# A change to a kernel

A Trainium2 kernel in raw Bass. Each change is traced through the code before it is run; then its result is given, and at the end why.

## The inputs

From the reference program:

~~~python
D_MODEL = 1024
BATCH = 1
SEQ = 1024
DEPTH = 2
N_EVEN = (DEPTH + 1) // 2
N_ODD = DEPTH // 2
LRU_WIDTH = 512
LRU_BLOCKS = 8
LRU_BLOCK = LRU_WIDTH // LRU_BLOCKS
LRU_CONV = 4
LRU_C = 8.0
MLA_HEADS = 8
Q_LORA = 256
KV_LORA = 128
QK_NOPE = 64
QK_ROPE = 32
V_HEAD = 64
ROPE_THETA = 10000.0
Q_BLOCK = 128
EVEN_IN = 2 * LRU_WIDTH + Q_LORA + KV_LORA + QK_ROPE
EVEN_MIX = LRU_WIDTH + MLA_HEADS * V_HEAD
M_HEADS = 4
M_QK = 128
M_V = 256
M_CHUNK = 64
GATE_CAP = 15.0
ODD_IN = 2 * M_HEADS * M_QK + 2 * M_HEADS * M_V + 2 * M_HEADS
ODD_MIX = M_HEADS * M_V
D_FF = 2816
FFN_CONV = 3
EPS = 1e-6
kernel_name = "hybrid_rglru_mla_mlstm_convffn"
~~~

The reference program's inputs, by name, type and shape:

~~~text
x: float32 [1, 1024, 1024]
positions: int32 [1, 1024]
e_norm_g: float32 [1, 1024]
e_w_in: float32 [1, 1024, 1440]
e_lru_conv_w: float32 [1, 4, 512]
e_lru_conv_b: float32 [1, 512]
e_lru_w_a: float32 [1, 8, 64, 64]
e_lru_b_a: float32 [1, 8, 64]
e_lru_w_x: float32 [1, 8, 64, 64]
e_lru_b_x: float32 [1, 8, 64]
e_lru_lambda: float32 [1, 512]
e_q_norm_g: float32 [1, 256]
e_w_qb: float32 [1, 256, 768]
e_kv_norm_g: float32 [1, 128]
e_w_kvb: float32 [1, 128, 1024]
e_w_out: float32 [1, 1024, 1024]
o_norm_g: float32 [1, 1024]
o_w_in: float32 [1, 1024, 3080]
o_b_igate: float32 [1, 4]
o_b_fgate: float32 [1, 4]
o_out_norm_g: float32 [1, 1024]
o_w_out: float32 [1, 1024, 1024]
f_norm_g: float32 [2, 1024]
f_w_up: float32 [2, 1024, 5632]
f_conv_w: float32 [2, 3, 5632]
f_conv_b: float32 [2, 5632]
f_w_down: float32 [2, 2816, 1024]
final_norm_g: float32 [1024]
~~~

## The kernel

This version passes the check below. Parts that the changes do not touch are left out, as marked.

~~~python
from contextlib import ExitStack
import numpy as np
import concourse.bass as bass
from concourse import mybir
ALU = mybir.AluOpType
ACT = mybir.ActivationFunctionType
F32 = mybir.dt.float32
F32R = mybir.dt.float32r
I32 = mybir.dt.int32
AX_X = mybir.AxisListType.X
P = 128
D = 1024
S = 1024
HALF = 512
KT = D // P
TT = S // P
EPS = 1e-6
LRU_W = 512
LRU_T = LRU_W // P
# ... lines 20 to 22 left out
NOPE, ROPE, VH = 64, 32, 64
QK = NOPE + ROPE
# ... lines 25 to 27 left out
GATE_CAP = 15.0
D_FF = 2816
FT = D_FF // P
FG = FT // 2
RING = 4
STAGE = 2
T_L0_OUT = 2 * LRU_T + 4
T_FFN0 = T_L0_OUT + KT
T_L1 = T_FFN0 + 3 * FT
T_L1_V = T_L1 + 2 * MH
T_L1_O = T_L1_V + 8
T_L1_OUT = T_L1_O + KT
T_FFN1 = T_L1_OUT + KT
# ... lines 41 to 48 left out
NPAR = _n
C_ID, C_ONE, C_TRI, C_MASKQ, C_MASKS, C_ROPE = 0, P, 2 * P, 3 * P, 4 * P, 5 * P
# ... lines 51 to 60 left out
        self.eng, self.sem, self.n, self.shift = eng, sem, 0, 0
    def link(self, ins):
        ins.then_inc(self.sem, 1)
        self.n += 1
        self.eng.wait_ge(self.sem, self.shift + self.n)
    def add(self, ins):
        ins.then_inc(self.sem, 1)
        self.n += 1
        return self.n
# ... lines 70 to 77 left out
def build(nc, wt, xt, pos, par, con, wqb, wkvb, wlru, wg, spill, out, upto=4):
    with ExitStack() as ctx:
# ... lines 80 to 82 left out
        def sem(name):
            if name not in sems:
                sems[name] = ctx.enter_context(nc.semaphore(name))
            return sems[name]
# ... lines 87 to 89 left out
        KB = 1024
# ... lines 91 to 97 left out
        ahi = at("ahi", 40 * KB, [P, KT, S], F32R)
        alo = at("alo", 72 * KB, [P, KT, S], F32R)
# ... lines 100 to 102 left out
        pars = at("pars", c0, [P, NPAR])
# ... lines 104 to 108 left out
        sq = at("sq", nw, [P, 2, S])
        xnf = at("xnf", nw + 8 * KB, [P, 2, S])
        acc = at("acc", nw + 16 * KB, [P, S])
        diag = at("diag", nw + 16 * KB, [P, S])
        sqb = at("sqb", sh, [P, 2, S])
        diagb = at("diagb", sh + 8 * KB, [P, S])
        hT = at("hT", sh, [P, KT, S])
# ... lines 116 to 132 left out
        lat = at("lat", x0, [P, 3, S])
# ... lines 134 to 141 left out
        hid_hi = at("hid_hi", sh + 32 * KB, [P, 2, S], F32R)
        hid_lo = at("hid_lo", sh + 40 * KB, [P, 2, S], F32R)
        upg = at("upg", sh + 48 * KB, [P, S + 2])
        upv = at("upv", sh + 52 * KB + 32, [P, S + 2])
        cvg = at("cvg", sh + 56 * KB + 64, [P, S])
        cvv = at("cvv", sh + 60 * KB + 64, [P, S])
# ... lines 148 to 178 left out
        ident = cons[:, C_ID:C_ID + P]
        ones = cons[:, C_ONE:C_ONE + P]
# ... lines 181 to 183 left out
        std, rstd = small[:, 0:8], small[:, 8:16]
        eps = small[:, 16:17]
# ... lines 186 to 189 left out
        one_col = ones[:, 0:1]
# ... lines 191 to 195 left out
            return [(a, min(4, qt + 1 - a)) for a in range(0, qt + 1, 4)]
# ... lines 197 to 205 stand in the diff
        def _(sp):
            sp.dma_start(cons[:], con).then_inc(sem("const_in"), 16)
            sp.dma_start(pars[:], par).then_inc(sem("const_in"), 16)
            def load(t, n, round_):
                if n is not None:
                    sp.wait_ge(w_ready, n)
                sp.dma_start(stage[:, round_, :], wt[bass.ds(t * P, P), :]).then_inc(w_landed[round_], 16)
            for t in range(STAGE):
                load(t, None, t)
# ... lines 215 to 224 stand in the diff
                slot, st = r % RING, r % STAGE
                pool.wait_ge(w_landed[st], landed)
                if used is not None:
# ... lines 228 to 231 left out
                nc.gpsimd.tensor_tensor(wlo[:, slot, :], stage[:, st, :], whi[:, slot, :].bitcast(F32),
                                        ALU.subtract).then_inc(w_ready, 1)
# ... lines 234 to 236 left out
            with pool.Fori(1, TILES // RING) as i:
                for r in range(RING):
                    split(r, (i * (RING // STAGE) + r // STAGE + 1) * 16, i * RING + r + 1,
# ... lines 240 to 335 stand in the diff
            return ps[:, bank:bank + 2, :].rearrange("p a b -> p (a b)")
        def product3(bank, wcols, slot, rhs_k, k_first, k_last, tok):
            hi, lo = whi[:, slot, wcols], wlo[:, slot, wcols]
# ... lines 339 to 341 left out
        def m_tile(pe, t, slot, banks, evac=None, xn=None):
            pe.wait_ge(w_ready, t + 1)
            for s in range(2):
                if evac is not None:
                    evac(s)
                for k in range(KT):
                    if xn is not None:
                        xn(k, s)
                    mm = product3(ps[:, banks[s], :], slice(k * P, (k + 1) * P), slot,
# ... lines 351 to 378 stand in the diff
                                          (hid_hi[:, j, :], hid_lo[:, j, :]), j == 0, j == 1,
                                          slice(s * HALF, (s + 1) * HALF))
                            if n == 2 * KT - 1:
# ... lines 382 to 387 stand in the diff
                if not last:
# ... lines 389 to 400 stand in the diff
                n -= max(0, min(t, b) - a)
            for f in (T_FFN0, T_FFN1):
# ... lines 403 to 405 left out
        def act_mlp(act, ch, L, t0):
            hb = half_base(t0)
            def evac(n, t, gv, first=False):
                buf = upg if gv == 0 else upv
                if not first:
                    act.wait_ge(sem(L + "conv"), n * 2 + gv - 1)
                for s in range(2):
# ... lines 413 to 416 left out
                    nc.scalar.copy(buf[:, 2 + s * HALF:2 + (s + 1) * HALF],
                                   ps[:, 2 * gv + s, :]).then_inc(sem(L + "up_read"), 1)
            def finish(n, j, down=None):
                act.wait_ge(sem(L + "conv"), n * 2 + 2)
                nc.scalar.activation(cvg[:, :], cvg[:, :], ACT.Silu).then_inc(sem(L + "silu"), 1)
                act.wait_ge(sem(L + "prod"), n + 1)
                if down is not None:
                    act.wait_ge(w_used, down)
                nc.scalar.copy(hid_hi[:, j, :], cvv[:, :]).then_inc(sem(L + "hid_hi"), 1)
# ... lines 426 to 432 stand in the diff
                    finish(g * 2 + 2, 0, down=t + 6)
            for gv in range(2):
                evac(0, t0, gv, first=True)
# ... lines 436 to 439 left out
        def dve_mlp(dve, ch, L, t0, layer, next_norm):
            col = _cols[f"conv{layer}"]
            def conv_step(n, gv, i):
                def w(i):
                    return pars[:, bass.ds(n * 8 + (col + gv * 4 + i), 1)]
                src, dst = (upg, cvg) if gv == 0 else (upv, cvv)
                if i == 0:
                    dve.wait_ge(sem(L + "up_read"), n * 4 + 2 * gv + 2)
# ... lines 448 to 453 left out
                                                   op0=ALU.mult, op1=ALU.add).then_inc(sem(L + "conv"), 1)
            def conv(n, gv):
                for i in range(3):
                    conv_step(n, gv, i)
            def prod(n):
                dve.wait_ge(sem(L + "silu"), n + 1)
                nc.vector.tensor_tensor(cvv[:, :], cvg[:, :], cvv[:, :], ALU.mult).then_inc(sem(L + "prod"), 1)
            def lo(n, j):
                dve.wait_ge(sem(L + "hid_hi"), n + 1)
# ... lines 463 to 472 stand in the diff
                            dve.wait_ge(w_used, t_last + 1)
                        h = hT[:, m, s * HALF:(s + 1) * HALF]
                        nc.vector.tensor_tensor(h, h, ps[:, 4 + n % 4, :], ALU.add).then_inc(sem(L + "added"), 1)
# ... lines 476 to 487 stand in the diff
                    between = {n + 1: lambda n=n: conv_step(g * 2 + 2, 1, n) for n in range(3)}
                    between[7] = lambda: prod(g * 2 + 2)
                add(g, t + (3 if last else 5), last, between)
                if not last:
                    lo(g * 2 + 2, 0)
            dve.sem_inc(sem(L + "added"), 4)
# ... lines 494 to 504 left out
        def m_tiles(pe, t0, count, read, ready):
            with pe.Fori(0, count // 4) as i:
                for b in range(4):
# ... lines 508 to 514 stand in the diff
                for s in range(2):
                    if s == 0:
                        dve.wait_ge(half_done, hb + m + 1)
                    else:
# ... lines 519 to 533 stand in the diff
                    t = i * 4 + 2 * jj
                    m_tile(pe, t, 2 * jj, (0, 1), lambda s: pe.wait_ge(sem("xr_read"), j * 2 + 1),
                           lambda k, s: pe.wait_ge(sem("norm_ready"), s * KT + k + 1))
# ... lines 537 to 547 left out
            pe.wait_ge(sem("xr_read"), 2 * LRU_T + 1)
# ... lines 549 to 560 stand in the diff
            for c in range(TT):
# ... lines 562 to 565 left out
            def project(h, par, part):
# ... lines 567 to 571 left out
                if part < 2:
                    for k in range(2):
                        mm = nc.tensor.matmul(ps[:, 0, :], wh[:, par, k * P:(k + 1) * P], lat[:, k, tok],
# ... lines 575 to 648 left out
            head_pair(HEADS // 2 - 1, last=True)
# ... lines 650 to 658 stand in the diff
                    for k in range(KT):
                        wk, tok = slice(k * P, (k + 1) * P), slice(s * HALF, (s + 1) * HALF)
                        nc.tensor.matmul(ps[:, 4 + s, :], wghi[:, wk], ahi[:, k, tok], start=(k == 0), stop=False)
                        nc.tensor.matmul(ps[:, 4 + s, :], wghi[:, wk], alo[:, k, tok], start=False, stop=False)
                        mm = nc.tensor.matmul(ps[:, 4 + s, :], wglo[:, wk], ahi[:, k, tok], start=False,
                                              stop=(k == KT - 1))
                    mm.then_inc(sem("g_mm"), 1)
            def gates_turn():
                pe.wait_ge(sem("g_in"), 1)
                for c in range(TT):
                    mm = nc.tensor.transpose(ps[:, 6, c * 8:(c + 1) * 8], grow[:, c * P:(c + 1) * P], ident[0:8, 0:8])
# ... lines 670 to 689 left out
            def gates_stabilisers():
                pe.wait_ge(sem("g_MT"), 1)
# ... lines 692 to 698 stand in the diff
                    t = T_L1 + 2 * h + qk
                    m_tile(pe, t, t % RING, (2 * qk, 2 * qk + 1),
# ... lines 701 to 766 left out
            def chunk_turn(c):
                for b in range(2):
# ... lines 769 to 772 left out
                    for i in range(4):
                        h, e = 2 * b + i // 2, i % 2
                        mm = nc.tensor.transpose(ps[:, 7, i * P:(i + 1) * P], mhn[:, h, e * P:(e + 1) * P], ident)
# ... lines 776 to 785 left out
            chunk_turn(TT - 1)
# ... lines 787 to 795 stand in the diff
            for name in ("xr_read", "gelu", "lru_r", "lru_i", "probs"):
# ... lines 797 to 810 stand in the diff
            def lru_par(j, n):
                return pars[:, bass.ds(j * 8 + (_cols["lru"] + n), 1)]
# ... lines 813 to 815 left out
            nc.scalar.activation(tab[64:128, :], lat[64:128, 1, :], ACT.Sin,
                                 scale=cons[64:128, C_ROPE + 3:C_ROPE + 4]).then_inc(sem("tab_ready"), 1)
            with act.Fori(0, LRU_T // 2) as i:
                for jj in range(2):
# ... lines 820 to 839 left out
                    nc.scalar.activation(lc[:, :], lr[:, :], ACT.Exp,
                                         scale=small[:, bass.ds(j + 80, 1)]).then_inc(sem("lru_a"), 1)
                    act.wait_ge(sem("lru_a"), j + 1)
                    nc.scalar.activation(lr[:, :], lr[:, :], ACT.Tanh,
                                         scale=small[:, bass.ds(j + 20, 1)]).then_inc(sem("lru_u"), 1)
                    act.wait_ge(sem("lru_u"), j + 1)
                    nc.scalar.activation(ls[:, :], lr[:, :], ACT.Sqrt).then_inc(sem("lru_sq"), 1)
# ... lines 847 to 850 left out
            def latent(n, t, banks):
                act.wait_ge(w_used, t + 1)
# ... lines 853 to 864 stand in the diff
                nc.scalar.copy(ahi[:, j, :], ylru[:, j, :]).then_inc(sem("lru_hi"), 1)
            for c in range(TT):
                act.wait_ge(sem("v_mm"), c + 1)
                nc.scalar.copy(vtok[:, c, :], ps[:, 2 + c % 2, :]).then_inc(sem("v_read"), 1)
# ... lines 869 to 924 left out
            head_pair(HEADS // 2 - 1, last=True)
# ... lines 926 to 941 stand in the diff
            hb = half_base(T_L1)
            def head_part(h, qk):
                for s in range(2):
                    if s == 0:
                        act.wait_ge(half_done, hb + 2 * h + qk + 1)
                    else:
                        act.wait_ge(w_used, T_L1 + 2 * h + qk + 1)
# ... lines 949 to 1023 left out
            act.wait_ge(w_used, T_L1_OUT)
            for m in range(KT):
                act.wait_ge(sem("y_gated"), 2 * m + 2)
                nc.scalar.copy(ahi[:, m, :].rearrange("p (c t) -> p c t", c=TT),
                               vaug[:, :, m // 2, (m % 2) * P:(m % 2 + 1) * P]).then_inc(sem("L1hi"), 1)
# ... lines 1029 to 1041 stand in the diff
            for name in ("ylru", "xc_ready", "y_read", "o_read"):
                dve.sem_inc(sem(name), 1)
            nc.vector.memset(eps, EPS).then_inc(sem("eps_set"), 1)
            dve.sem_inc(sem("L0res"), 4)
# ... lines 1046 to 1055 left out
            ch.link(nc.vector.tensor_scalar(ang, posf, rc(0), None, ALU.mult))
# ... lines 1057 to 1063 stand in the diff
                elif k == 4:
# ... lines 1065 to 1071 stand in the diff
            ch.link(nc.vector.tensor_tensor(l1, l1, l2, ALU.mult))
# ... lines 1073 to 1084 left out
            with dve.Fori(0, LRU_T // 2) as i:
                ch.enter(i, 2 * 7)
                for jj in range(2):
# ... lines 1088 to 1106 left out
                    ch.link(nc.vector.tensor_tensor_scan(y, lc[:, :], ls[:, :], 0.0, ALU.mult, ALU.add))
                    dve.wait_ge(sem("gelu"), j + 1 + 1)
# ... lines 1109 to 1115 stand in the diff
            dve.wait_ge(w_used, T_L0_OUT)
            dve.wait_ge(sem("tab_ready"), 1)
            a32, b32 = slice(NOPE, QK), slice(QK, P)
            kr = spread_banks(6)
# ... lines 1120 to 1126 stand in the diff
                                               ).then_inc(sem("q_normed"), 1)
            for j in range(LRU_T):
                dve.wait_ge(sem("lru_hi"), j + 1)
                nc.vector.tensor_tensor(alo[:, j, :], ylru[:, j, :], ahi[:, j, :].bitcast(F32),
                                        ALU.subtract).then_inc(sem("lru_split"), 1)
# ... lines 1132 to 1186 left out
            with dve.Fori(0, HEADS // 2 - 1) as p:
                ch.enter(p, 36)
# ... lines 1189 to 1200 stand in the diff
            nc.vector.tensor_tensor(gz, ps[:, 6, 0:8 * TT], pcol("gate_b", 0, 8 * TT), ALU.add
# ... lines 1202 to 1204 left out
            nc.vector.scalar_tensor_tensor(out=ga.rearrange("p (c g) -> p c g", c=TT), in0=tv[:, :, 0:MH],
                                           scalar=GATE_CAP, in1=ps[:, 5, 0:32].rearrange("p (c g) -> p c g", c=TT),
                                           op0=ALU.mult, op1=ALU.add).then_inc(sem("g_a"), 1)
# ... lines 1208 to 1310 left out
            for m in range(KT):
                dve.wait_ge(sem("L1hi"), m + 1)
                nc.vector.tensor_tensor(alo[:, m, :].rearrange("p (c t) -> p c t", c=TT),
# ... lines 1314 to 1327 stand in the diff
def _mlp_tiles(up, down):
    def ups(f):
        return [_m_tile(up, slice(f * P, (f + 1) * P)), _m_tile(up, slice(D_FF + f * P, D_FF + (f + 1) * P))]
    tiles = ups(0)
# ... lines 1332 to 1342 left out
    tiles = []
# ... lines 1344 to 1348 left out
    half = ROPE // 2
# ... lines 1350 to 1400 left out
        parts = [columns(r[g * D_FF:(g + 1) * D_FF]) for g in range(2) for r in rows]
# ... lines 1402 to 1415 left out
    xt = np.ascontiguousarray(a["x"][0].T)
# ... lines 1417 to 1427 left out
~~~

## The check

Each version is built for the chip and then run in the instruction-level simulator with its race detector on. The run must end, and the outputs must be finite and agree with the reference within bounds. A version can fail by a data race, a semaphore race, a deadlock, NaN or inf, wrong values, a read of memory that it has not written, or a refusal by the build. The simulator fills memory that was never written with NaN and refuses most reads of bytes that still belong to an earlier tile. The race detector takes semaphore waits and drains, with what follows from them, as order. Queue order serves between TensorE's matmuls and transposes, except in the row-tile case below; on another engine it does not order a compute instruction's write after an earlier compute instruction's read, whatever the distance. It also counts as data races, when nothing orders them, two engines on one PSUM bank and 32-partition quadrant, reads included; two matmuls from different row tiles of one tiling mode into one bank and quadrant; and two Pool instructions in which different Q7 cores both read or both write the same 16 partitions, the cores being counted from each operand's start partition. A wait on an engine's compute instruction covers its earlier compute instructions. Most reads of SBUF or PSUM bytes last written under another tensor's name are refused, padding included.

## Change 1, to the kernel above

~~~diff
--- before.py
+++ after.py
@@ -197,9 +197,11 @@
         def pcol(name, i, n=1):
             return pars[:, _cols[name] + i:_cols[name] + i + n]
         ps = psum("ps", [P, 8, HALF])
+        all_tokens = [slice(s * HALF, (s + 1) * HALF) for s in range(2)]
         w_landed = [sem(f"w_landed{n}") for n in range(STAGE)]
         w_hi, w_ready, w_used = sem("w_hi"), sem("w_ready"), sem("w_used")
         x_in = [sem(f"x_in{k}") for k in range(KT)]
+        x_second = [sem(f"x_second{k}") for k in range(KT)]
         half_done = sem("half_done")
         block = ctx.enter_context(nc.Block())
         @block.sync
@@ -215,10 +217,12 @@
             with sp.Fori(1, TILES // STAGE) as i:
                 for r in range(STAGE):
                     load(i * STAGE + r, (i - 1) * STAGE + r + 1, r)
-            for k in range(KT):
-                sp.wait_ge(sem("fin_ready"), k + 1)
-                sp.dma_start(out[k * P:(k + 1) * P, :], hT[:, k, :]).then_inc(sem("out_done"), 16)
-            sp.wait_ge(sem("out_done"), 16 * KT)
+            for s in range(2):
+                for k in range(KT):
+                    sp.wait_ge(sem("fin_ready"), s * KT + k + 1)
+                    sp.dma_start(out[k * P:(k + 1) * P, all_tokens[s]], hT[:, k, all_tokens[s]]
+                                 ).then_inc(sem("out_done"), 16)
+            sp.wait_ge(sem("out_done"), 16 * 2 * KT)
         @block.gpsimd
         def _(pool):
             def split(r, landed, hi_count, used):
@@ -240,96 +244,100 @@
                           (i - 1) * RING + r + 1)
         norms = ["n0", "nk", "nq", "F0n", "n1", "F1n", "nf"]
         small_norms = {"nk": 1, "nq": 2}
-        halves_first = ("n0",)
-        def pieces(name):
-            if name in halves_first:
-                return [(k, slice(s * HALF, (s + 1) * HALF)) for s in range(2) for k in range(KT)]
-            return [(k, slice(0, S)) for k in range(KT)]
+        norm_banks = {"n0": (6, 7), "nk": (0, 1), "nq": (4, 5), "F0n": (6, 7), "n1": (1, 4), "F1n": (6, 7),
+                      "nf": (1, 4)}
+        tile_by_tile = ("nk", "nq", "F0n", "F1n")
+        def units(name):
+            tiles = small_norms.get(name, KT)
+            if name in tile_by_tile:
+                return [(k, s) for k in range(tiles) for s in range(2)]
+            return [(k, s) for s in range(2) for k in range(tiles)]
         def nbase(name, kind):
             before = norms[:norms.index(name)]
             wide = [n for n in before if n not in small_norms]
-            if kind == "sq":
-                return sum(small_norms.get(n, KT + 1) for n in before)
-            if kind == "acc":
-                return (KT - 2) * len(wide)
-            if kind == "mean":
-                return len(before)
-            if kind in ("diag", "bc"):
-                return 2 * len(before)
-            return sum(len(pieces(n)) for n in wide)
-        def pe_mean(pe, name, bank, squares, dg):
-            tiles = small_norms.get(name)
-            def add(src, first, last, c):
-                return nc.tensor.matmul(ps[:, bank, c:c + 1], src[:, c * P:(c + 1) * P], one_col,
-                                        start=first and c == 0, stop=last, skip_group_check=True)
-            if tiles is None:
-                pe.wait_ge(sem("norm_acc"), nbase(name, "acc") + KT - 2)
-                for c in range(TT):
-                    add(acc, True, False, c)
-                for s in range(2):
-                    pe.wait_ge(sem("norm_sq"), nbase(name, "sq") + KT + s)
-                    for c in range(4 * s, 4 * s + 4):
-                        mm = add(squares[:, 1, :], False, True, c)
+            return {"sq": sum(len(units(n)) for n in before), "acc": 2 * (KT - 2) * len(wide),
+                    "half": 2 * len(before), "piece": 2 * KT * len(wide)}[kind]
+        def sq_count(name, k, s):
+            return nbase(name, "sq") + units(name).index((k, s)) + 1
+        def acc_count(name, k, s):
+            return nbase(name, "acc") + [u for u in units(name) if 1 <= u[0] <= KT - 2].index((k, s)) + 1
+        def pe_sums(pe, name, s, squares):
+            bank = norm_banks[name][s]
+            def add(src, first, last):
+                for c in range(4):
+                    mm = nc.tensor.matmul(ps[:, bank, c:c + 1], src[:, (4 * s + c) * P:(4 * s + c + 1) * P], one_col,
+                                          start=first and c == 0, stop=last, skip_group_check=True)
+                return mm
+            if name in small_norms:
+                for k in range(small_norms[name]):
+                    pe.wait_ge(sem("norm_sq"), sq_count(name, k, s))
+                    mm = add(squares[:, k, :], k == 0, k == small_norms[name] - 1)
             else:
-                for k in range(tiles):
-                    pe.wait_ge(sem("norm_sq"), nbase(name, "sq") + k + 1)
-                    for c in range(TT):
-                        mm = add(squares[:, k, :], k == 0, k == tiles - 1, c)
+                pe.wait_ge(sem("norm_acc"), acc_count(name, KT - 2, s))
+                add(acc, True, False)
+                pe.wait_ge(sem("norm_sq"), sq_count(name, KT - 1, s))
+                mm = add(squares[:, (KT - 1) % 2, :], False, True)
             mm.then_inc(sem("norm_mean"), 1)
-            for s in range(2):
-                pe.wait_ge(sem("norm_diag"), nbase(name, "diag") + s + 1)
-                nc.tensor.matmul(ps[:, bank + s, :], ones, dg[:, s * HALF:(s + 1) * HALF],
-                                 start=True, stop=True).then_inc(sem("norm_bc"), 1)
-        def act_squares(act, name, src, squares, ready=None):
-            tiles = small_norms.get(name)
-            scale = float(tiles or KT) ** -0.5 * float(P) ** -0.5
-            for k in range(tiles or KT):
-                if ready is not None:
-                    ready(k)
-                if k >= 2:
-                    act.wait_ge(sem("norm_acc"), nbase(name, "acc") + max(1, k - 2))
-                parts = 2 if tiles is None and k == KT - 1 else 1
-                for s in range(parts):
-                    tok = slice(s * S // parts, (s + 1) * S // parts)
-                    nc.scalar.activation(squares[:, k % 2, tok], src(k)[:, tok], ACT.Square,
-                                         scale=scale).then_inc(sem("norm_sq"), 1)
-        def act_std(act, name, bank):
-            act.wait_ge(sem("norm_mean"), nbase(name, "mean") + 1)
-            nc.scalar.activation(std, ps[:, bank, 0:TT], ACT.Sqrt, bias=eps).then_inc(sem("norm_std"), 1)
-        def act_round(act, name):
-            for n, (k, tok) in enumerate(pieces(name)):
-                act.wait_ge(sem("norm_xn"), nbase(name, "xn") + n + 1)
-                nc.scalar.copy(ahi[:, k, tok], xnf[:, n % 2, 0:tok.stop - tok.start]).then_inc(sem("norm_hi"), 1)
-        def dve_accumulate(dve, name, k):
-            dve.wait_ge(sem("norm_sq"), nbase(name, "sq") + k + 1)
+        def pe_spread(pe, name, s, dg):
+            pe.wait_ge(sem("norm_diag"), nbase(name, "half") + s + 1)
+            nc.tensor.matmul(ps[:, norm_banks[name][s], :], ones, dg[:, all_tokens[s]],
+                             start=True, stop=True).then_inc(sem("norm_bc"), 1)
+        def act_square(act, name, k, s, src, squares):
+            scale = float(small_norms.get(name, KT)) ** -0.5 * float(P) ** -0.5
             if k >= 2:
-                dve.wait_ge(sem("norm_acc"), nbase(name, "acc") + k - 1)
-            nc.vector.tensor_tensor(acc[:, :], sq[:, 0, :] if k == 1 else acc[:, :], sq[:, k % 2, :],
-                                    ALU.add).then_inc(sem("norm_acc"), 1)
-        def dve_factor(dve, ch, name, dg):
-            dve.wait_ge(sem("norm_std"), nbase(name, "mean") + 1)
-            ch.link(nc.vector.reciprocal(rstd, std))
-            for s in range(2):
-                nc.vector.tensor_tensor(dg[:, s * HALF:(s + 1) * HALF].rearrange("p (c t) -> p c t", c=4),
-                                        ident.unsqueeze(1).to_broadcast([P, 4, P]),
-                                        rstd[:, 4 * s:4 * s + 4].unsqueeze(2).to_broadcast([P, 4, P]),
-                                        ALU.mult).then_inc(sem("norm_diag"), 1)
-            dve.wait_ge(sem("norm_bc"), nbase(name, "bc") + 2)
-        def dve_norm(dve, ch, name, gain, bank):
-            dve_factor(dve, ch, name, diag)
-            work = pieces(name)
+                act.wait_ge(sem("norm_acc"), acc_count(name, max(1, k - 2), s))
+            nc.scalar.activation(squares[:, k % 2, all_tokens[s]], src[:, all_tokens[s]], ACT.Square,
+                                 scale=scale).then_inc(sem("norm_sq"), 1)
+        def act_std(act, name, s):
+            act.wait_ge(sem("norm_mean"), nbase(name, "half") + s + 1)
+            nc.scalar.activation(std[:, 4 * s:4 * s + 4], ps[:, norm_banks[name][s], 0:4], ACT.Sqrt,
+                                 bias=eps).then_inc(sem("norm_std"), 1)
+        def act_squares(act, name, ready, std_at=None):
+            for n, (k, s) in enumerate(units(name)):
+                ready(k, s)
+                act_square(act, name, k, s, hT[:, k, :], sq)
+                if n == std_at:
+                    act_std(act, name, 0)
+        def act_round(act, name, std_0=False):
+            if std_0:
+                act_std(act, name, 0)
+            for n in range(2 * KT):
+                if n == 1:
+                    act_std(act, name, 1)
+                act.wait_ge(sem("norm_xn"), nbase(name, "piece") + n + 1)
+                nc.scalar.copy(ahi[:, n % KT, all_tokens[n // KT]], xnf[:, n % 2, 0:HALF]
+                               ).then_inc(sem("norm_hi"), 1)
+        def dve_accumulate(dve, name, k, s):
+            dve.wait_ge(sem("norm_sq"), sq_count(name, k, s))
+            if k >= 2:
+                dve.wait_ge(sem("norm_acc"), acc_count(name, k - 1, s))
+            nc.vector.tensor_tensor(acc[:, all_tokens[s]], (sq[:, 0, :] if k == 1 else acc)[:, all_tokens[s]],
+                                    sq[:, k % 2, all_tokens[s]], ALU.add).then_inc(sem("norm_acc"), 1)
+        def dve_diagonal(dve, ch, name, s, dg):
+            dve.wait_ge(sem("norm_std"), nbase(name, "half") + s + 1)
+            ch.link(nc.vector.reciprocal(rstd[:, 4 * s:4 * s + 4], std[:, 4 * s:4 * s + 4]))
+            nc.vector.tensor_tensor(dg[:, all_tokens[s]].rearrange("p (c t) -> p c t", c=4),
+                                    ident.unsqueeze(1).to_broadcast([P, 4, P]),
+                                    rstd[:, 4 * s:4 * s + 4].unsqueeze(2).to_broadcast([P, 4, P]),
+                                    ALU.mult).then_inc(sem("norm_diag"), 1)
+        def dve_norm(dve, ch, name, gain):
+            work = [(n % KT, all_tokens[n // KT]) for n in range(2 * KT)]
             def lo(n):
                 k, tok = work[n]
-                dve.wait_ge(sem("norm_hi"), nbase(name, "hi") + n + 1)
-                nc.vector.tensor_tensor(alo[:, k, tok], xnf[:, n % 2, 0:tok.stop - tok.start],
-                                        ahi[:, k, tok].bitcast(F32), ALU.subtract).then_inc(sem("norm_ready"), 1)
+                dve.wait_ge(sem("norm_hi"), nbase(name, "piece") + n + 1)
+                nc.vector.tensor_tensor(alo[:, k, tok], xnf[:, n % 2, 0:HALF], ahi[:, k, tok].bitcast(F32),
+                                        ALU.subtract).then_inc(sem("norm_ready"), 1)
             for n, (k, tok) in enumerate(work):
+                if n % KT == 0:
+                    dve.wait_ge(sem("norm_bc"), nbase(name, "half") + n // KT + 1)
                 if n >= 2:
                     lo(n - 2)
-                    dve.wait_ge(sem("norm_ready"), nbase(name, "ready") + n - 1)
-                nc.vector.scalar_tensor_tensor(out=xnf[:, n % 2, 0:tok.stop - tok.start], in0=hT[:, k, tok],
-                                               scalar=pcol(gain, k), in1=spread_banks(bank)[:, tok], op0=ALU.mult,
+                    dve.wait_ge(sem("norm_ready"), nbase(name, "piece") + n - 1)
+                nc.vector.scalar_tensor_tensor(out=xnf[:, n % 2, 0:HALF], in0=hT[:, k, tok], scalar=pcol(gain, k),
+                                               in1=ps[:, norm_banks[name][n // KT], :], op0=ALU.mult,
                                                op1=ALU.mult).then_inc(sem("norm_xn"), 1)
+                if n == 2:
+                    dve_diagonal(dve, ch, name, 1, diag)
             lo(len(work) - 2)
             lo(len(work) - 1)
         def spread_banks(bank):
@@ -351,28 +359,32 @@
                                   (ahi[:, k, :], alo[:, k, :]), k == 0, k == KT - 1,
                                   slice(s * HALF, (s + 1) * HALF))
                 mm.then_inc(half_done if s == 0 else w_used, 1)
-        def two_m_tiles(pe, t, ready):
-            pe.wait_ge(w_ready, t + 2)
-            for k in range(KT):
-                ready(k)
-                for n in range(2):
-                    for s in range(2):
+        def normed_tiles(pe, t, name, count=2):
+            pe.wait_ge(w_ready, t + count)
+            for s in range(2):
+                for k in range(KT):
+                    if s == 0 and k == 4:
+                        pe_spread(pe, name, 1, diag)
+                    pe.wait_ge(sem("norm_ready"), nbase(name, "piece") + s * KT + k + 1)
+                    for n in range(count):
                         mm = product3(ps[:, 2 * n + s, :], slice(k * P, (k + 1) * P), (t + n) % RING,
-                                      (ahi[:, k, :], alo[:, k, :]), k == 0, k == KT - 1,
-                                      slice(s * HALF, (s + 1) * HALF))
+                                      (ahi[:, k, :], alo[:, k, :]), k == 0, k == KT - 1, all_tokens[s])
                         if k == KT - 1:
                             mm.then_inc(half_done if s == 0 else w_used, 1)
-        def pe_mlp(pe, L, t0):
+        def pe_mlp(pe, L, t0, next_norm):
             up_read, added = sem(L + "up_read"), sem(L + "added")
             def up(t, slot, n, gv):
                 m_tile(pe, t, slot, (2 * gv, 2 * gv + 1),
                        lambda s: pe.wait_ge(up_read, n * 4 + 2 * gv + s - 3))
-            def down(t, slots, g):
+            def down(t, slots, g, last):
                 pe.wait_ge(w_ready, t + 2)
-                pe.wait_ge(sem(L + "hid"), g * 2 + 2)
-                for m in range(KT):
-                    for s in range(2):
-                        n = m * 2 + s
+                if not last:
+                    pe.wait_ge(sem(L + "hid"), g * 2 + 2)
+                for n in range(2 * KT):
+                    m, s = (n % KT, n // KT) if last else (n // 2, n % 2)
+                    if last and m == 0:
+                        pe.wait_ge(sem(L + "hid"), g * 2 + 2 + s)
+                    if True:
                         pe.wait_ge(added, g * 2 * KT + (n + 1))
                         for j in range(2):
                             mm = product3(ps[:, 4 + n % 4, :], slice(m * P, (m + 1) * P), slots[j],
@@ -382,6 +394,8 @@
                                 mm.then_inc(w_used, 1)
                         if n < 2 * KT - 1:
                             mm.then_inc(sem(L + "down"), 1)
+                        if last and n == KT + 4:
+                            pe_sums(pe, next_norm, 0, sq)
             def pair(t, tm, g, last=False):
                 for gv in range(2):
                     up(t + gv, (tm + gv) % RING, g * 2 + 1, gv)
@@ -389,12 +403,14 @@
                     for gv in range(2):
                         up(t + 2 + gv, (tm + 2 + gv) % RING, g * 2 + 2, gv)
                 d = 2 if last else 4
-                down(t + d, ((tm + d) % RING, (tm + d + 1) % RING), g)
-            two_m_tiles(pe, t0, lambda k: pe.wait_ge(sem("norm_ready"), nbase(L + "n", "ready") + k + 1))
+                down(t + d, ((tm + d) % RING, (tm + d + 1) % RING), g, last)
+            normed_tiles(pe, t0, L + "n")
             with pe.Fori(0, (FG - 1) // 2) as i:
                 for j in range(2):
                     pair(i * 12 + (t0 + 2 + 6 * j), (t0 + 2 + 6 * j) % RING, i * 2 + j)
             pair(t0 + 2 + 6 * (FG - 1), (t0 + 2 + 6 * (FG - 1)) % RING, FG - 1, last=True)
+            pe_spread(pe, next_norm, 0, diag)
+            pe_sums(pe, next_norm, 1, sq)
         def half_base(t):
             n = t
             for a, b in ((T_L1_V, T_L1_V + 8),):
@@ -426,7 +442,17 @@
             def pair(t, g, last=False):
                 for gv in range(2):
                     evac(g * 2 + 1, t, gv)
-                finish(g * 2 + 1, 1)
+                    if last and gv == 0:
+                        n = g * 2 + 1
+                        act.wait_ge(sem(L + "conv"), n * 2 + 1)
+                        nc.scalar.activation(cvg[:, :], cvg[:, :], ACT.Silu).then_inc(sem(L + "silu"), 1)
+                if last:
+                    for s in range(2):
+                        act.wait_ge(sem(L + "prod"), n + 1 + s)
+                        nc.scalar.copy(hid_hi[:, 1, all_tokens[s]], cvv[:, all_tokens[s]]
+                                       ).then_inc(sem(L + "hid_hi"), 1)
+                else:
+                    finish(g * 2 + 1, 1)
                 if not last:
                     for gv in range(2):
                         evac(g * 2 + 2, t + 2, gv)
@@ -463,10 +489,23 @@
                 nc.vector.tensor_tensor(hid_lo[:, j, :], cvv[:, :], hid_hi[:, j, :].bitcast(F32),
                                         ALU.subtract).then_inc(sem(L + "hid"), 1)
                 dve.wait_ge(sem(L + "hid"), n + 1)
+            def last_half(n, s):
+                tok, w = all_tokens[s], [pars[:, n * 8 + col + 4 + i:n * 8 + col + 5 + i] for i in range(4)]
+                dve.wait_ge(sem(L + "up_read"), n * 4 + 3 + s)
+                dst = cvv[:, tok]
+                ch.link(nc.vector.tensor_scalar(dst, upv[:, tok], w[0], w[3], ALU.mult, ALU.add))
+                for i in (1, 2):
+                    ch.link(nc.vector.scalar_tensor_tensor(out=dst, in0=upv[:, tok.start + i:tok.stop + i], scalar=w[i],
+                                                           in1=dst, op0=ALU.mult, op1=ALU.add))
+                dve.wait_ge(sem(L + "silu"), n + 1)
+                nc.vector.tensor_tensor(dst, cvg[:, tok], dst, ALU.mult).then_inc(sem(L + "prod"), 1)
+                dve.wait_ge(sem(L + "hid_hi"), n + 1 + s)
+                nc.vector.tensor_tensor(hid_lo[:, 1, tok], dst, hid_hi[:, 1, tok].bitcast(F32),
+                                        ALU.subtract).then_inc(sem(L + "hid"), 1)
             def add(g, t_last, last, between):
-                for m in range(KT):
-                    for s in range(2):
-                        n = m * 2 + s
+                for n in range(2 * KT):
+                    m, s = (n % KT, n // KT) if last else (n // 2, n % 2)
+                    if True:
                         if n < 2 * KT - 1:
                             dve.wait_ge(sem(L + "down"), g * (2 * KT - 1) + (n + 1))
                         else:
@@ -476,12 +515,19 @@
                         if n in between:
                             between[n]()
                     if last and m >= 2:
-                        dve_accumulate(dve, next_norm, m - 1)
+                        dve_accumulate(dve, next_norm, m - 1, s)
+                    if last and n == KT + 6:
+                        dve_diagonal(dve, ch, next_norm, 0, diag)
             def pair(t, g, last=False):
-                for gv in range(2):
-                    conv(g * 2 + 1, gv)
-                prod(g * 2 + 1)
-                lo(g * 2 + 1, 1)
+                if last:
+                    conv(g * 2 + 1, 0)
+                    for s in range(2):
+                        last_half(g * 2 + 1, s)
+                else:
+                    for gv in range(2):
+                        conv(g * 2 + 1, gv)
+                    prod(g * 2 + 1)
+                    lo(g * 2 + 1, 1)
                 between = {}
                 if not last:
                     conv(g * 2 + 2, 0)
@@ -508,7 +554,7 @@
                     m_tile(pe, i * 4 + (t0 + b), (t0 + b) % RING, (2 * (b % 2), 2 * (b % 2) + 1),
                            lambda s: pe.wait_ge(read, i * 8 + (2 * b + s + 1)),
                            ready if b == 0 else None)
-        def dve_out(dve, L, t0, x_count, next_norm):
+        def dve_out(dve, ch, L, t0, x_count, next_norm):
             hb = half_base(t0)
             for m in range(KT):
                 dve.wait_ge(x_in[m], x_count)
@@ -519,15 +565,19 @@
                         dve.wait_ge(w_used, t0 + m + 1)
                     h = hT[:, m, s * HALF:(s + 1) * HALF]
                     nc.vector.tensor_tensor(h, h, ps[:, 2 * (m % 2) + s, :], ALU.add).then_inc(sem(L + "res"), 1)
-                if m >= 2:
-                    dve_accumulate(dve, next_norm, m - 1)
+                    if m >= 2:
+                        dve_accumulate(dve, next_norm, m - 1, s)
+            dve_diagonal(dve, ch, next_norm, 0, diag)
         @block.tensor
         def _(pe):
             for name in ("lru_pre", "yt"):
                 pe.sem_inc(sem(name), 1)
             pe.sem_inc(sem("o"), 2)
             pe.wait_ge(sem("const_in"), 32)
-            pe_mean(pe, "n0", 6, sq, diag)
+            pe_sums(pe, "n0", 0, sq)
+            pe_spread(pe, "n0", 0, diag)
+            pe_sums(pe, "n0", 1, sq)
+            pe_spread(pe, "n0", 1, diag)
             with pe.Fori(0, LRU_T // 2) as i:
                 for jj in range(2):
                     j = i * 2 + jj
@@ -549,12 +599,18 @@
             m_tile(pe, t, t % RING, (0, 1))
             pe.wait_ge(sem("gelu"), LRU_T + 1)
             m_tile(pe, t + 1, (t + 1) % RING, (2, 3))
-            pe_mean(pe, "nk", 0, sqb, diagb)
+            for s in range(2):
+                pe_sums(pe, "nk", s, sqb)
+            for s in range(2):
+                pe_spread(pe, "nk", s, diagb)
             pe.wait_ge(sem("lru_r"), LRU_T + 1)
             m_tile(pe, t + 2, (t + 2) % RING, (4, 5))
             pe.wait_ge(sem("lru_i"), LRU_T + 1)
             m_tile(pe, t + 3, (t + 3) % RING, (6, 7))
-            pe_mean(pe, "nq", 4, sqb, diagb)
+            for s in range(2):
+                pe_sums(pe, "nq", s, sqb)
+            for s in range(2):
+                pe_spread(pe, "nq", s, diagb)
             pe.wait_ge(sem("wb_in"), 32)
             pe.wait_ge(sem("kv_normed"), 1)
             wv = wkvb_s[:, :].rearrange("p (h e) -> p h e", h=HEADS)[:, :, NOPE:NOPE + VH]
@@ -650,9 +706,10 @@
             pe.wait_ge(sem("lru_split"), LRU_T)
             pe.wait_ge(sem("y_read"), len(turns) * (HEADS // 2) + 1)
             m_tiles(pe, T_L0_OUT, KT, sem("L0res"), None)
-            pe_mean(pe, "F0n", 6, sq, diag)
-            pe_mlp(pe, "F0", T_FFN0)
-            pe_mean(pe, "n1", 4, sq, diag)
+            for s in range(2):
+                pe_sums(pe, "F0n", s, sq)
+            pe_spread(pe, "F0n", 0, diag)
+            pe_mlp(pe, "F0", T_FFN0, "n1")
             def gate_product():
                 pe.wait_ge(sem("wg_split"), 1)
                 for s in range(2):
@@ -692,7 +749,7 @@
                 nc.tensor.transpose(ps[:, 7, 256:288], gMT[0:32, :], ident[0:32, 0:32]).then_inc(sem("g_M"), 1)
             behind = [None, None, gates_turn, gates_sum, gates_rows, gates_ends, gates_spread,
                       gates_stabilisers]
-            two_m_tiles(pe, T_L1, lambda k: pe.wait_ge(sem("norm_ready"), nbase("n1", "ready") + k + 1))
+            normed_tiles(pe, T_L1, "n1")
             gate_product()
             for h in range(1, MH):
                 for qk in range(2):
@@ -787,9 +844,11 @@
             pe.wait_ge(sem("m_y"), 8 * TT)
             m_tiles(pe, T_L1_O, KT, sem("sigo"), None)
             m_tiles(pe, T_L1_OUT, KT, sem("L1res"), lambda k, s: pe.wait_ge(sem("L1mix"), k + 1))
-            pe_mean(pe, "F1n", 6, sq, diag)
-            pe_mlp(pe, "F1", T_FFN1)
-            pe_mean(pe, "nf", 0, sq, diag)
+            for s in range(2):
+                pe_sums(pe, "F1n", s, sq)
+            pe_spread(pe, "F1n", 0, diag)
+            pe_mlp(pe, "F1", T_FFN1, "nf")
+            pe_spread(pe, "nf", 1, diag)
         @block.scalar
         def _(act):
             ch = Chain(act, sem("act_chain"))
@@ -797,14 +856,15 @@
                 act.sem_inc(sem(name), 1)
             act.sem_inc(sem("pt_read"), 2)
             act.dma_start(posi[64:128, :], pos[64:128, :]).then_inc(sem("pos_in"), 16)
-            for k in range(KT):
-                act.dma_start(hT[:, k, :], xt[k * P:(k + 1) * P, :]).then_inc(x_in[k], 16)
+            for s in range(2):
+                for k in range(KT):
+                    act.dma_start(hT[:, k, all_tokens[s]], xt[k * P:(k + 1) * P, all_tokens[s]]
+                                  ).then_inc((x_in, x_second)[s][k], 16)
             act.dma_start(wlru_s[:], wlru).then_inc(sem("wlru_in"), 16)
             act.dma_start(wkvb_s[:], wkvb).then_inc(sem("wb_in"), 16)
             act.wait_ge(sem("const_in"), 32)
             act.wait_ge(sem("eps_set"), 1)
-            act_squares(act, "n0", lambda k: hT[:, k, :], sq, lambda k: act.wait_ge(x_in[k], 16))
-            act_std(act, "n0", 6)
+            act_squares(act, "n0", lambda k, s: act.wait_ge((x_in, x_second)[s][k], 16), KT + 1)
             act_round(act, "n0")
             act.wait_ge(sem("lam_abs"), 1)
             nc.scalar.activation(l1, l0, ACT.Exp).then_inc(sem("lam_exp"), 1)
@@ -853,12 +913,18 @@
                 nc.scalar.copy(lat[:, n, :], spread_banks(banks)).then_inc(sem("lat_in"), 1)
             latent(2, t, 0)
             act.wait_ge(sem("lat_in"), 1)
-            act_squares(act, "nk", lambda k: lat[:, 2, :], sqb)
+            for s in range(2):
+                act_square(act, "nk", 0, s, lat[:, 2, :], sqb)
             latent(0, t + 1, 2)
-            act_std(act, "nk", 0)
+            for s in range(2):
+                act_std(act, "nk", s)
             latent(1, t + 2, 4)
-            act_squares(act, "nq", lambda k: lat[:, k, :], sqb, lambda k: act.wait_ge(sem("lat_in"), k + 2))
-            act_std(act, "nq", 4)
+            for k in range(2):
+                act.wait_ge(sem("lat_in"), k + 2)
+                for s in range(2):
+                    act_square(act, "nq", k, s, lat[:, k, :], sqb)
+            for s in range(2):
+                act_std(act, "nq", s)
             act.wait_ge(w_used, T_L0_OUT)
             for j in range(LRU_T):
                 act.wait_ge(sem("ylru"), j + 1 + 1)
@@ -926,16 +992,13 @@
             act.wait_ge(sem("o"), 8 * HEADS + 2)
             for k in range(KT):
                 act.dma_start(hT[:, k, :], xt[k * P:(k + 1) * P, :]).then_inc(x_in[k], 16)
-            act_squares(act, "F0n", lambda k: hT[:, k, :], sq, lambda k: act.wait_ge(sem("L0res"), 2 * k + 6))
-            act_std(act, "F0n", 6)
-            act_round(act, "F0n")
+            act_squares(act, "F0n", lambda k, s: act.wait_ge(sem("L0res"), 2 * k + s + 5))
+            act_round(act, "F0n", std_0=True)
             act_mlp(act, ch, "F0", T_FFN0)
             last_added = 2 * KT * (FG - 1) + 4
-            act_squares(act, "n1", lambda k: hT[:, k, :], sq,
-                        lambda k: act.wait_ge(sem("F0added"), last_added + 2 * k + 2))
+            act_squares(act, "n1", lambda k, s: act.wait_ge(sem("F0added"), last_added + KT * s + k + 1), KT + 5)
             act.dma_start(spill, hT[:, :, :].rearrange("p a b -> p (a b)")).then_inc(sem("spilled"), 16)
             act.dma_start(wgs[:], wg).then_inc(sem("wg_in"), 16)
-            act_std(act, "n1", 4)
             act_round(act, "n1")
             act.wait_ge(sem("wg_in"), 16)
             nc.scalar.copy(wghi[:], wgs[:]).then_inc(sem("wg_hi"), 1)
@@ -1029,13 +1092,11 @@
             act.wait_ge(sem("L1mix"), KT)
             for k in range(KT):
                 act.dma_start(hT[:, k, :], spill[:, k * S:(k + 1) * S]).then_inc(x_in[k], 16)
-            act_squares(act, "F1n", lambda k: hT[:, k, :], sq, lambda k: act.wait_ge(sem("L1res"), 2 * k + 6))
-            act_std(act, "F1n", 6)
-            act_round(act, "F1n")
+            act_squares(act, "F1n", lambda k, s: act.wait_ge(sem("L1res"), 2 * k + s + 5))
+            act_round(act, "F1n", std_0=True)
             act_mlp(act, ch, "F1", T_FFN1)
-            act_squares(act, "nf", lambda k: hT[:, k, :], sq,
-                        lambda k: act.wait_ge(sem("F1added"), last_added + 2 * k + 2))
-            act_std(act, "nf", 0)
+            act_squares(act, "nf", lambda k, s: act.wait_ge(sem("F1added"), last_added + KT * s + k + 1), KT + 5)
+            act_std(act, "nf", 1)
         @block.vector
         def _(dve):
             ch = Chain(dve, sem("dve_chain"))
@@ -1057,7 +1118,7 @@
             ch.link(nc.vector.tensor_scalar(posf, ang, 1.0 / TWO_PI, rc(1), ALU.mult, ALU.add))
             ch.link(nc.vector.tensor_scalar(posf, posf, MAGIC, MAGIC, ALU.add, ALU.subtract))
             for k in range(1, KT - 1):
-                dve_accumulate(dve, "n0", k)
+                dve_accumulate(dve, "n0", k, 0)
                 if k <= 3:
                     ch.link(nc.vector.scalar_tensor_tensor(out=ang, in0=posf, scalar=-(RED1, RED2, RED3)[k - 1],
                                                            in1=ang, op0=ALU.mult, op1=ALU.add))
@@ -1065,7 +1126,11 @@
                     ch.link(nc.vector.tensor_scalar(ang, ang, rc(2), SIN_MAX, ALU.add, ALU.min))
                 elif k == 5:
                     nc.vector.tensor_scalar(ang, ang, -SIN_MAX, None, ALU.max).then_inc(sem("angles"), 1)
-            dve_norm(dve, ch, "n0", "e_g", 6)
+            for k in range(1, KT - 1):
+                dve_accumulate(dve, "n0", k, 1)
+                if k == 2:
+                    dve_diagonal(dve, ch, "n0", 0, diag)
+            dve_norm(dve, ch, "n0", "e_g")
             dve.wait_ge(sem("lam_exp"), 1)
             ch.link(nc.vector.tensor_scalar(l2, l1, 2.0, None, ALU.add))
             ch.link(nc.vector.reciprocal(l2, l2))
@@ -1109,7 +1174,9 @@
                     nc.vector.tensor_tensor(y, y, lg[:, :], ALU.mult).then_inc(sem("ylru"), 1)
             ch.leave(LRU_T // 2)
             dve.wait_ge(sem("lat_in"), 1)
-            dve_factor(dve, ch, "nk", diagb)
+            for s in range(2):
+                dve_diagonal(dve, ch, "nk", s, diagb)
+            dve.wait_ge(sem("norm_bc"), nbase("nk", "half") + 2)
             nc.vector.scalar_tensor_tensor(out=lat[:, 2, :], in0=lat[:, 2, :], scalar=pcol("kv_g", 0),
                                            in1=spread_banks(0), op0=ALU.mult, op1=ALU.mult
                                            ).then_inc(sem("kv_normed"), 1)
@@ -1120,7 +1187,9 @@
             nc.vector.tensor_tensor(rt1[a32, :], kr[a32, :], tab[a32, :], ALU.mult)
             ch.link(nc.vector.tensor_tensor(rt2[a32, :], kr[b32, :], tab[b32, :], ALU.mult))
             nc.vector.tensor_tensor(kpe[a32, :], rt1[a32, :], rt2[a32, :], ALU.add).then_inc(sem("kpe_ready"), 1)
-            dve_factor(dve, ch, "nq", diagb)
+            for s in range(2):
+                dve_diagonal(dve, ch, "nq", s, diagb)
+            dve.wait_ge(sem("norm_bc"), nbase("nq", "half") + 2)
             for k in range(2):
                 nc.vector.scalar_tensor_tensor(out=lat[:, k, :], in0=lat[:, k, :], scalar=pcol("q_g", k),
                                                in1=spread_banks(4), op0=ALU.mult, op1=ALU.mult
@@ -1189,12 +1258,12 @@
                 head_pair(p)
             ch.leave(HEADS // 2 - 1)
             head_pair(HEADS // 2 - 1, last=True)
-            dve_out(dve, "L0", T_L0_OUT, 32, "F0n")
-            dve_norm(dve, ch, "F0n", "f_g0", 6)
+            dve_out(dve, ch, "L0", T_L0_OUT, 32, "F0n")
+            dve_norm(dve, ch, "F0n", "f_g0")
             dve_mlp(dve, ch, "F0", T_FFN0, 0, "n1")
             dve.sem_inc(sem("sigo"), 4)
             dve.sem_inc(sem("L1res"), 4)
-            dve_norm(dve, ch, "n1", "o_g", 4)
+            dve_norm(dve, ch, "n1", "o_g")
             dve.wait_ge(sem("wg_hi"), 1)
             nc.vector.tensor_tensor(wglo[:], wgs[:], wghi[:].bitcast(F32), ALU.subtract).then_inc(sem("wg_split"), 1)
             dve.wait_ge(sem("g_pre"), 1)
@@ -1314,14 +1383,18 @@
                                         vaug[:, :, m // 2, (m % 2) * P:(m % 2 + 1) * P],
                                         ahi[:, m, :].bitcast(F32).rearrange("p (c t) -> p c t", c=TT),
                                         ALU.subtract).then_inc(sem("L1mix"), 1)
-            dve_out(dve, "L1", T_L1_OUT, 48, "F1n")
-            dve_norm(dve, ch, "F1n", "f_g1", 6)
+            dve_out(dve, ch, "L1", T_L1_OUT, 48, "F1n")
+            dve_norm(dve, ch, "F1n", "f_g1")
             dve_mlp(dve, ch, "F1", T_FFN1, 1, "nf")
-            dve_factor(dve, ch, "nf", diag)
-            for k in range(KT):
-                nc.vector.scalar_tensor_tensor(out=hT[:, k, :], in0=hT[:, k, :], scalar=pcol("fin_g", k),
-                                               in1=spread_banks(0), op0=ALU.mult, op1=ALU.mult
-                                               ).then_inc(sem("fin_ready"), 1)
+            for s in range(2):
+                dve.wait_ge(sem("norm_bc"), nbase("nf", "half") + s + 1)
+                for k in range(KT):
+                    h = hT[:, k, all_tokens[s]]
+                    nc.vector.scalar_tensor_tensor(out=h, in0=h, scalar=pcol("fin_g", k),
+                                                   in1=ps[:, norm_banks["nf"][s], :], op0=ALU.mult, op1=ALU.mult
+                                                   ).then_inc(sem("fin_ready"), 1)
+                    if s == 0 and k == 2:
+                        dve_diagonal(dve, ch, "nf", 1, diag)
 def _m_tile(w, cols):
     k = w.shape[0] // P
     return w[:, cols].reshape(k, P, P).transpose(1, 0, 2).reshape(P, k * P)
~~~

### Trace

1. The diff, in order.
 - Setup and `sp`: `all_tokens` and eight `x_second` semaphores are added, and output leaves in 16 half-row DMAs.
 - Norm helpers: every norm is split into halves. `norm_banks` is added, counts come from `units`, and `acc`/`diag` are used per half.
 - PE: `two_m_tiles` becomes `normed_tiles`. The last `down` runs half-major and has `pe_sums` inside it.
 - ACT `pair`: in the last pair, Silu moves ahead of the `gv=1` evacuation and the `hid_hi` copies are halved.
 - DVE: adds `last_half`, a half-major `add`, and `dve_out` with per-half accumulation.
 - Call sites: n0, nk, nq, F0n, n1, F1n and nf, the halved `hT` load, and the `fin_ready` loop.

2. Counts. `norm_sq` has 16 units for each wide norm, 2 for nk and 4 for nq. `norm_acc` has 12 per wide norm. nq is tile-major: ACT's loop (k outer, s inner) gives (0,0),(0,1),(1,0),(1,1), matching `sq_count`. F0n in `dve_out` accumulates (1,0),(1,1)…(6,1), matching the filtered list. n1 in `add` gives s=0 for n=2..7 and s=1 for n=10..15, which is s-major. All agree.

3. Can `sq` be overwritten early? k=2 and k=3 wait for acc(1,s). k=4 waits for acc(2,s), which consumed slot 0. k=7 waits for acc(5,s), which consumed slot 1. The other half lies in other bytes. Safe.

4. `acc` and `diag` start at the same address. Is `acc` half 1 spoiled by `diag` half 0? Each covers only its 2 KiB half. `diag` half s is written after `norm_std`, which follows `norm_mean`, so PE has finished `acc` half s. The next norm writes `acc` after DVE waited for `norm_bc`. No read finds the other name's bytes.

5. n0 progress. The DVE first loop makes acc 1..6, and PE `pe_sums` 0 needs acc 6 and sq 8. ACT runs `act_std` 0 after unit 9, before unit 10. DVE reaches `dve_diagonal` 0 after acc(2,1), which needs unit 10. PE spread 0 then sums 1 need acc 12 and sq 16. ACT std 1 comes at round n=1, after xn 1, which needs bc 1. DVE diagonal 1 at n=2 needs std 2, issued by ACT before its second rounding. `lo(1)` comes later, at n=3. No cycle.

6. Halved `hT` load: who proves half 1 landed before DVE reads it? ACT waits `x_second[k]` before sq(k,1), and DVE's n=8 wait on bc 2 follows sq 16. `x_in[k]` still gets 16 per round, so the waits for 32 and 48 keep their meaning. Each in-flight load has its own semaphore, so the Trainium skill's DMA warning about two transfers sharing one does not bite.

7. nk and nq. nk sums go to banks 0 and 1 after `latent(2,t,0)` read both, ordered by `norm_sq`. `act_std` nk precedes `latent(1,...)`, whose product PE issues only after spread nk, so no deadlock. nq overwrites `sqb[:,0]` after both nk means were waited for. The nq `std` write follows PE's nk diagonal waits. DVE reads `spread_banks(0)` and `spread_banks(4)` after base+2, matching the banks.

8. Bank 1 for n1 half 0. `normed_tiles` writes banks 0 and 2 at s=0, then 1 and 3 at s=1. Does PE write bank 1 while DVE reads the factor? The first s=1 product waits for the ninth `norm_ready`, from `lo(8)` at DVE n=10; pieces 0..7 are past. In `down`, sums in bank 1 come after `hid` 22 and 23, which follow `up_read` of gv=0. ACT has left the bank.

9. Bank 4 for n1/nf half 1. The last user is down n=12, read by DVE's add. Sums 1 wait for acc(6,1), issued after add n=15. Spread 1 into bank 4 waits for `diag`, after ACT's `std`. `gate_product` writes banks 4 and 5 only after `norm_ready` 16, past DVE's last factor read. The PSUM collision rule is kept at each transfer.

10. Spread 1 inside `normed_tiles` at k=4: PE has seen piece 3 ready (`lo(3)` at DVE n=5), and diagonal 1 was issued at n=2. DVE n=8 waits for bc 2, which needs nothing beyond this. For F0n bank 7 is used, outside banks 0..3. No cycle.

11. Last pair, g=10, n=21. Before it, `silu`, `prod`, `hid_hi` and `hid` stand at 21. ACT waits conv 43, produced by conv(21,0), and Silu gives 22. DVE waits `up_read` 87 and 88. ACT waits `prod` 22 and 23, DVE waits `hid_hi` 22 and 23, and PE waits `hid` 22 at n=0 and 23 at n=8. Everything matches. No printed wait asks for conv 44; F1 has its own semaphore.

12. Conv boundary. `last_half` s=0 reads `upv` up to column 513; ACT's half 1 starts at 514. s=1 reads 512..1025 after both evacuations. Weights `n*8+col+4+i` equal the gv=1 index. Each intermediate is linked; the final `hid_lo` reads `dst` after `hid_hi`, which depends on `prod`. The skill's warning that DRAIN does not protect read-after-write is met by these waits. The first tap's lines are left out; its bias form cannot be compared.

13. Half-major `down` and `add`. PE n waits added g*16+n+1, with 4 pre-added, so bank 4+n%4 is free. PE n=12 waits acc(6,0), made at DVE n=7, and sq(7,0), which needs add 8. ACT unit 13 needs add n=13 and acc(3,1) at DVE n=12, then std 0. DVE diagonal 0 at n=14 finds mean 1 posted by PE after n=12. PE n=15 needs 12 real adds. It runs through.

14. `pe_sums` flags: only c=0 starts. The skill says `first_mm` clears the bank's bits, so columns 1..3 overwrite once, and the second pass adds. `act_std` reads just four written columns.

15. nf end. Spread 0 and sums 1 end `pe_mlp`, and spread 1 waits for the diagonal at s=0, k=2, whose `std` ACT issues last. In-place `hT` writes follow bc s, hence all squares of that half. `fin_ready` 1..16 matches the DMA waits, and `out_done` reaches 256. The spill DMA still follows the last `added`.

16. `rstd` and `std` reuse. The next norm's reciprocal comes after DVE waited for the earlier bc, which follows the diagonal's read. `xnf` reuse at the next norm follows PE's `norm_ready` waits. Closed.

17. Weighing. No fault is found. The riskiest new access is PE's write of bank 1 in `normed_tiles` for n1 at s=1, closed by the `norm_ready` wait for `s * KT + k + 1`. Residual doubt lies in left-out lines, such as the first conv tap and the semaphore total. The forecast is a pass.

Verdict before the run: it passes the check (chance of passing: 87 in 100).

### Result

The version passed the check.

## Why change 1 passed

A near version failed with a semaphore race:

~~~text
SemaphoreRace: Activation (I-6009) waits for semaphore $105 x_in0 >= 16, which can be met by Activation (I-5988) (incremented it to 16) and also by Activation (I-5996) (incremented it to 32): on hardware the wait may pass after either.
~~~

From that version to this one:

~~~diff
--- before.py
+++ after.py
@@ -202,4 +202,5 @@
         w_hi, w_ready, w_used = sem("w_hi"), sem("w_ready"), sem("w_used")
         x_in = [sem(f"x_in{k}") for k in range(KT)]
+        x_second = [sem(f"x_second{k}") for k in range(KT)]
         half_done = sem("half_done")
         block = ctx.enter_context(nc.Block())
@@ -858,10 +859,11 @@
             for s in range(2):
                 for k in range(KT):
-                    act.dma_start(hT[:, k, all_tokens[s]], xt[k * P:(k + 1) * P, all_tokens[s]]).then_inc(x_in[k], 16)
+                    act.dma_start(hT[:, k, all_tokens[s]], xt[k * P:(k + 1) * P, all_tokens[s]]
+                                  ).then_inc((x_in, x_second)[s][k], 16)
             act.dma_start(wlru_s[:], wlru).then_inc(sem("wlru_in"), 16)
             act.dma_start(wkvb_s[:], wkvb).then_inc(sem("wb_in"), 16)
             act.wait_ge(sem("const_in"), 32)
             act.wait_ge(sem("eps_set"), 1)
-            act_squares(act, "n0", lambda k, s: act.wait_ge(x_in[k], 16 * (s + 1)), KT + 1)
+            act_squares(act, "n0", lambda k, s: act.wait_ge((x_in, x_second)[s][k], 16), KT + 1)
             act_round(act, "n0")
             act.wait_ge(sem("lam_abs"), 1)
@@ -1257,5 +1259,5 @@
             ch.leave(HEADS // 2 - 1)
             head_pair(HEADS // 2 - 1, last=True)
-            dve_out(dve, ch, "L0", T_L0_OUT, 48, "F0n")
+            dve_out(dve, ch, "L0", T_L0_OUT, 32, "F0n")
             dve_norm(dve, ch, "F0n", "f_g0")
             dve_mlp(dve, ch, "F0", T_FFN0, 0, "n1")
@@ -1382,5 +1384,5 @@
                                         ahi[:, m, :].bitcast(F32).rearrange("p (c t) -> p c t", c=TT),
                                         ALU.subtract).then_inc(sem("L1mix"), 1)
-            dve_out(dve, ch, "L1", T_L1_OUT, 64, "F1n")
+            dve_out(dve, ch, "L1", T_L1_OUT, 48, "F1n")
             dve_norm(dve, ch, "F1n", "f_g1")
             dve_mlp(dve, ch, "F1", T_FFN1, 1, "nf")
~~~

The place most likely to break was the split `hT` load, where each tile now arrives in two DMAs, issued eight apart with no wait between them. The version gives each half its own semaphore: `.then_inc((x_in, x_second)[s][k], 16)`. The square then waits for `(x_in, x_second)[s][k]` at 16, so exactly one DMA can meet each wait.

The near version put both halves on `x_in[k]` and waited for `16 * (s + 1)`. Its message names `x_in0 >= 16`, which I-5988 (to 16) and I-5996 (to 32) can both meet. The ids are eight apart, as k=0 of the two s passes over eight tiles would be. With `x_second` present, `x_in[k]` receives one initial load, so `dve_out` waits for 32 and 48 where the near version waited for 48 and 64.

The deciding rule comes from the message: a wait must not be reachable through different increments that nothing orders. The skill page on DMA agrees. The engines of a DMA finish independently, so part of a second DMA's increments can fill the count before the first has landed, and one semaphore is needed per in-flight transfer that is waited for by itself. Stale data from the near version on a chip is likely by that page, but not run.

The trace in hindsight. The forecast was right. Step 6 decided the case: it noted that `x_in[k]` "still gets 16 per round", that the waits for 32 and 48 keep their meaning, and that separate semaphores answer the skill's warning on shared ones. That is the fault the near version's run shows.

The counts in steps 11 and 13 recompute: conv 43, `up_read` 87 and 88, `prod` 22 and 23, and 12 real adds before down n=15.

Step 12 left the first conv tap open because its lines are not printed, and step 17 added the semaphore total. The pass settles both for the build and the simulator; behaviour on the chip is not run.

To carry over. When one load is split into two DMAs in flight together, check that each has its own semaphore or that every wait on a shared one counts both, and recount later waits on the old semaphore for the increments it now receives.
